# A change to a kernel

A Trainium2 kernel in raw Bass. Each change is traced through the code before it is run; then its result is given, and at the end why.

## The inputs

From the reference program:

~~~python
D_MODEL = 1024
BATCH = 1
SEQ = 256
DEPTH = 2
H_A = 8
DH_A = 128
D_CQ = 256
ROT_A = DH_A // 4
H_IDX = 8
D_IDX = 64
ROT_IDX = D_IDX // 4
TOPK_MAX = 256
Q_BLOCK = 128
ROPE_THETA = 500000.0
MAX_POS_OFFSET = 1024
N_R = 64
H_R = D_MODEL // N_R
D_R = H_R * N_R
LORA_W = 64
LORA_A = 64
LORA_V = 32
LORA_G = 128
GN_EPS = 64e-5
D_FF = ((8 * D_MODEL // 3 + 127) // 128) * 128
CONV_W = 3
LN_EPS = 1e-5
ATT_SIZES = (D_CQ, DH_A, DH_A, D_IDX, H_IDX)
RWKV_SIZES = (D_R, D_R, D_R, LORA_W, LORA_A, LORA_G)
N_ATT = sum(ATT_SIZES)
N_GATE = 2 * D_MODEL
N_RWKV = sum(RWKV_SIZES)
N_IN0 = N_ATT + N_GATE + N_RWKV
N_IN = N_IN0 + LORA_V
kernel_name = 'hybrid_dsa_rwkv7_deepnorm_trunk'
~~~

The reference program's inputs, by name, type and shape:

~~~text
x: float32 [1, 256, 1024]
positions: int32 [1, 256]
w_in0: float32 [1024, 5960]
w_in_rest: float32 [1, 1024, 5992]
b_gate: float32 [2, 2048]
g_cq: float32 [2, 256]
w_uq: float32 [2, 256, 1024]
w_iq: float32 [2, 256, 512]
g_ik: float32 [2, 64]
b_ik: float32 [2, 64]
w_oa: float32 [2, 1024, 1024]
mu_rwkv: float32 [2, 3328]
mu_vres: float32 [1, 32]
w0: float32 [2, 1024]
w2: float32 [2, 64, 1024]
a0: float32 [2, 1024]
a2: float32 [2, 64, 1024]
v0: float32 [1, 1024]
v2: float32 [1, 32, 1024]
g2: float32 [2, 128, 1024]
k_k: float32 [2, 1024]
k_a: float32 [2, 1024]
r_k: float32 [2, 16, 64]
g_lnx: float32 [2, 1024]
b_lnx: float32 [2, 1024]
w_ob: float32 [2, 1024, 1024]
w_out: float32 [2, 1024, 1024]
ln1_g: float32 [2, 1024]
ln1_b: float32 [2, 1024]
w_up: float32 [2, 1024, 5632]
conv_w: float32 [2, 3, 2816]
conv_b: float32 [2, 2816]
w_down: float32 [2, 2816, 1024]
ln2_g: float32 [2, 1024]
ln2_b: float32 [2, 1024]
~~~

## The kernel

This version passes the check below. Parts that the changes do not touch are left out, as marked.

~~~python
import math
from contextlib import ExitStack
import numpy as np
import concourse.bass as bass
from concourse import mybir
F32 = mybir.dt.float32
F32R = mybir.dt.float32r
I32 = mybir.dt.int32
U32 = mybir.dt.uint32
ALU = mybir.AluOpType
ACT = mybir.ActivationFunctionType
AX = mybir.AxisListType.X
P = 128
D = 1024
T = 256
DEPTH = 2
TT = T // P
KB = D // P
# ... lines 19 to 38 left out
GB = KB // GROUPS
# ... lines 40 to 116 left out
class Steps:
    def __init__(self, sem, names):
        self.sem, self.names, self.value, self.next = sem, names, {}, 0
# ... lines 120 to 122 left out
    def __call__(self, r, name):
        return self.sem, self.value[r, name]
    def inc(self, r, name):
        self.next += 1
        assert self.value[r, name] == self.next, (r, name, self.value[r, name], self.next)
        return self.sem, 1
def trunk(nc, x_in, pos_in, stream, lora_in, cpar_in, rpar_in, const_in, masks_in, out, x_dram, v_dram):
    ctx = ExitStack()
    with ctx:
# ... lines 132 to 139 left out
        def sem(name):
            return ctx.enter_context(nc.semaphore(name))
        ps = ctx.enter_context(nc.psum_tensor("ps", [P, 8, 512], F32))
        def bank(n):
            return ps[:, n, :]
# ... lines 145 to 153 left out
        def tok(n):
            return ps[:, n, :].rearrange("p (b t) -> p b t", t=T)
        ring = sb_or_parts("ring", [P, RING, D])
        x_tok = sb_or_parts("x_tok", [P, TT, D])
        xT = sb_or_parts("xT", [P, KB, T])
# ... lines 159 to 215 left out
        diag = [t[:, :, :].rearrange("p a b -> p (a b)") for t in (Zs, Qs)]
# ... lines 217 to 236 left out
        mix_hi = [rounded["gates"][:, KB + i, :] for i in range(KB)]
        mix_lo = [rounded["gates"][:, i, :] for i in range(KB)]
        xT_hi, xT_lo = rounded["xT"], rounded["oT"]
        xr_hi = rounded["x_tok"][:, :, :].rearrange("p a b -> p (a b)")
        xr_lo = [rounded[f"yb_hi{j}"] for j in range(2)]
        hid_hi = [words(t)[:, T * i:T * i + T] for t in ("yb_hi0", "yb_hi1", "o_hi0", "o_hi1", "nT_rb", "ak_rk") for i in range(4)]
        hid_lo = ([rounded["gates"][:, i, :] for i in range(2 * KB)] + [rounded["yb"][:, i, :] for i in range(KB)])
# ... lines 244 to 256 left out
        C = {n: const[:, CONST_AT[n]:CONST_AT[n] + w] for n, w in CONST}
        ident, stack = C["ident"], C["stack"]
        def cp(layer, name, i=0, n=1):
            a = CPAR_AT[name] + i
            return cpar[:, layer, a:a + n]
# ... lines 262 to 266 left out
        HEADS = (q64(0), q64(1))
        OTHER = (q64(1), q64(0))
        R = DEPTH * GROUPS
        L2 = range(DEPTH)
# ... lines 271 to 277 stand in the diff
        stored = sem("stored")
        x_saved = sem("x_saved")
        x_back = sem("x_back")
        v_saved = sem("v_saved")
        v_back = sem("v_back")
        zeroed = sem("zeroed")
        tables_dve = sem("tables_dve")
        kid_half = sem("kid_half")
        tables = sem("tables")
        def used(l, kind, i):
            return slot_used, SLOT_AT[l, kind, i] + 1
# ... lines 289 to 307 left out
        def x_banks(l, w):
            d = pair_at[l, ("up", 0)] if w == "U" else 0
            return d % 2, (d + 1) % 2, 6, 7
# ... lines 311 to 313 left out
        act_dense = Steps(sem("act_dense"), [sum([[n] if n[0] in shifted + ("gate",) else
                                                  [n, (n, "tanh"), (n, "hi")] if n[0] == "up" else []
                                                  for k, n in pairs if k == l], []) for l in L2])
        dve_dense = Steps(sem("dve_dense"), [sum([[n] if n[0] in shifted + ("oa", "ob") else
# ... lines 318 to 321 left out
        def by_layer(name, steps):
            return Steps(sem(name), [steps] * DEPTH)
        def by_round(name, steps):
            return Steps(sem(name), [steps] * R)
        per_layer = len(SPLITS) // DEPTH
        KB_O = KB - 2 * OA_EARLY
        act_split = by_layer("act_split", list(range(per_layer)))
        dve_split = by_layer("dve_split", list(range(per_layer)))
        parts = ["o0", "o1", "yb0", "yb1"] + [f"mix{i}" for i in range(4)]
        act_parts = by_layer("act_parts", ["xr"] + parts)
        dve_parts = by_layer("dve_parts", ["xr"] + parts + [f"x{i}" for i in range(4)])
        act_mid = by_layer("act_mid", list(range(MID_PER_LAYER)))
        dve_mid = by_layer("dve_mid", list(range(MID_PER_LAYER)))
# ... lines 335 to 343 stand in the diff
                return ["add0", "st0", "add1", "st1", "mv0", "eps0", "c0", "add2", "st2", "add3", "st3", "mv1", "eps1",
                        "n0", "c1", "n1a", "n1b"]
            return ["add0", "st0", "add1", "st1", "mv0", "eps0", "c0", "add2", "st2", "dg0", "add3", "st3", "mv1", "eps1",
# ... lines 347 to 353 stand in the diff
                          + sum([[f"lg{g}", f"pT{g}", f"o{g}"] for g in range(GROUPS)], []))
        act_att = Steps(sem("act_att"), [["p", "ssq", "cqT", "kT", "qi", "qiT"]
                                         + (["s0", "s1", "s2", "s3", "q0", "s4", "s5", "q1"] if l else
# ... lines 357 to 360 left out
        dve_att = Steps(sem("dve_att"), [["wi", "kst", "kmv"] + rope("rk") + ["cq", "kic", "ki"] + rope("rki") + rope("rqi")
# ... lines 362 to 368 left out
        pool_att = by_layer("pool_att", ["eps", "rs"])
        pe_prep = Steps(sem("pe_prep"), [(["ss", "zw", "za"] if r % GROUPS else ["zw", "za", "ss"]) + (["zv"] if r >= GROUPS else []) + ["rnT", "rnx"]
                                         for r in range(R)])
        act_prep = Steps(sem("act_prep"), [["kk2", "thw", "tha", "P", "Pp", "iP", "kt"]
                                           + (["thv"] if r >= GROUPS else []) for r in range(R)])
        dve_prep = Steps(sem("dve_prep"), [(["ss"] if r % GROUPS else []) + ["s", "cum", "cp"]
# ... lines 375 to 394 left out
                                  for c in range(NCH)], []))
        dve_y = by_round("dve_y", ["y", "m", "m2", "yc", "v8", "yr", "yb1", "yb"])
        pool_y = by_round("pool_y", ["eps", "rstd"])
# ... lines 398 to 406 stand in the diff
            sp.dma_start(pos[:, :], pos_in).then_inc(inputs_in, 16)
            sp.dma_start(flat(cpar), cpar_in).then_inc(inputs_in, 16)
            sp.dma_start(masks[:, :, :, :].rearrange("p a l c -> p (a l c)"), masks_in).then_inc(inputs_in, 16)
            def refill(n, k, wait, value):
                sp.wait_ge(wait, value)
                src = stream[n] if isinstance(n, int) else stream[bass.ds(n, 1)].rearrange("a p d -> p (a d)")
                sp.dma_start(ring[:, k, :], src).then_inc(landed[k], 16)
            def save_x():
                for t, name in enumerate(("Bn0", "Bn1b")):
                    sp.wait_ge(*dve_x(0, name))
                    sp.dma_start(x_dram[t * P:t * P + P], x_tok[:, t, :]).then_inc(x_saved, 16)
            def load_x(l):
                sp.wait_ge(*used(l, "gate", 2 * KB - 1))
                if l:
                    sp.wait_ge(x_saved, 16 * TT)
                sp.dma_start(x_tok[:, :, :], (x_dram if l else x_in).rearrange("(a p) d -> p a d", p=P)
                             ).then_inc(x_back, 16)
            between = {SLOT_AT[l, "gate", 2 * KB - 1] + RING: (lambda l=l: load_x(l)) for l in L2}
            between[SLOT_AT[1, "att", 0] + RING] = save_x
            n = RING
            while n < len(SLOTS):
# ... lines 428 to 433 left out
                wait = dve_split.sem if split else slot_used
# ... lines 435 to 438 left out
                if last > first:
                    with sp.Fori(first, last) as i:
# ... lines 441 to 445 left out
            for t, name in enumerate(("Bn0", "Bn1b")):
                sp.wait_ge(*dve_x(DEPTH - 1, name))
                sp.dma_start(out[t * P:t * P + P], x_tok[:, t, :]).then_inc(stored, 16)
            sp.wait_ge(stored, 16 * TT)
        @block.gpsimd
        def _(pool):
# ... lines 452 to 459 left out
            def norm_rows(l, w):
# ... lines 461 to 463 left out
                else:
                    pool.wait_ge(*dve_x(l, "An1b"))
# ... lines 466 to 469 left out
            def norm_rsqrt(l, w):
                for t in range(TT):
                    pool.wait_ge(*dve_x(l, f"{w}eps{t}"))
# ... lines 473 to 509 left out
        def _(pe):
# ... lines 511 to 514 left out
            def pair_pieces(l, n, rhs):
                d = pair_at[l, n]
                dst = tok(d % 2)
                def piece(b, name, k0):
                    if b == 0 and k0 == 0 and d >= 2:
                        pe.wait_ge(*pair_free(*pairs[d - 2]))
                    if (l, *name) in MID_AT:
# ... lines 522 to 526 left out
                        for kb in range(k0, k0 + 4):
                            c = slice(kb * P, kb * P + P)
                            right = o_parts(kb) if n[0] == "oa" else (xr_hi[:, kb * T:kb * T + T], xr_lo[kb // 4][:, kb % 4, :])
                            mm = product(dst[:, b, :], (hi[:, c], lo[:, c]), right, kb == 0, kb == KB - 1)
                    else:
                        w = slot(l, *name)
                        for kb in range(k0, k0 + 4):
                            mm = pe.matmul(dst[:, b, :], w[:, kb * P:kb * P + P], rhs[:, kb, :],
                                           start=(kb == 0), stop=(kb == KB - 1))
                    if k0:
                        mm.then_inc(slot_used, 1)
# ... lines 538 to 553 left out
            def split_blocks(l, n, rhs):
                d = pair_at[l, n]
                def block(b, name):
# ... lines 557 to 559 left out
                    for kb in range(KB):
                        parts = rhs(kb)
                        if n == ("up", 0) and b == 0 and kb % 2 == 0:
                            pe.wait_ge(*dve_parts(l, f"x{kb // 2}"))
                        mm = product(tok(d % 2)[:, b, :], [x[:, kb * P:kb * P + P] for x in w], parts,
# ... lines 565 to 587 stand in the diff
                    pe.wait_ge(*act_lora(l, "tanh"))
                    pe.wait_ge(lora_landed, 32 * (l + 1))
                    pe.wait_ge(*act_att(l, "qT"))
                else:
                    pe.wait_ge(*act_att(l, f"o{g - 1}"))
                for b in range(GB):
                    c = (GB * g + b) * P
                    zw = pe.matmul(tok(6)[:, b, :], lora_w[0:64, 0, c:c + P], lora[0:64, 0, :], start=True, stop=True)
                    if b == GB - 1:
                        zw.then_inc(*pe_prep.inc(r, "zw"))
                    za = pe.matmul(tok(7)[:, b, :], lora_w[64:128, 0, c:c + P], lora[64:128, 0, :], start=True, stop=True)
                za.then_inc(*pe_prep.inc(r, "za"))
            def prep_v(r):
                l, g = divmod(r, GROUPS)
                if l:
                    pe.wait_ge(*dve_par(l, "lsig"))
                    pe.wait_ge(*act_prep(r, "thw"))
                    for b in range(GB):
                        c = (GB * g + b) * P
                        mm = pe.matmul(tok(6)[:, b, :], lora_w[:, 2, c:c + P], lora[:, 2, :], start=True, stop=True)
                    mm.then_inc(*pe_prep.inc(r, "zv"))
            def prep_ss(r):
# ... lines 610 to 615 left out
                for b in range(GB):
                    for t in range(TT):
                        j = 2 * (TT * b + t)
                        mm = pe.matmul(bank(4)[:, j:j + 2], tmp[:, b, t * P:t * P + P], C["hsel"], start=True, stop=True)
                mm.then_inc(*pe_prep.inc(r, "ss"))
            def prep_rnT(r):
                pe.wait_ge(*pool_prep(r, "rn"))
                pe.transpose(bank(4)[0:8, 128:256], rn[:, :], ident).then_inc(*pe_prep.inc(r, "rnT"))
# ... lines 624 to 639 left out
            def bonus(r):
# ... lines 641 to 643 left out
                pe.matmul(bank(6), C["bones"], flat(tmp), start=True, stop=True).then_inc(*pe_bonus.inc(r, "bonus"))
# ... lines 645 to 691 left out
            def wkv(r, fill):
# ... lines 693 to 780 left out
                for c in range(NCH):
# ... lines 782 to 804 left out
                        mm = per_head(y, rb, Qs[:, b, :], u, stop=(c == 0))
                        if c:
                            mm = per_head(y, r_of, s_old[:, b, :], u, start=False)
                    mm.then_inc(*pe_wkv.inc(r, f"y{c}"))
# ... lines 809 to 828 stand in the diff
                pair(l, ("rkv", 0), xT)
                pe.wait_ge(*dve_att(l, "cq"))
                for kb in range(2):
                    for t in range(TT):
                        mm = pe.transpose(tok(6)[:, kb, t * P:t * P + P], p_tok[:, t, kb * P:kb * P + P], ident)
                mm.then_inc(*pe_att.inc(l, "cqT"))
                pe.wait_ge(*dve_att(l, "rki"))
                for t in range(TT):
                    pe.transpose(bank(7)[:, t * P:t * P + P], p_tok[:, t, C_K:C_K + DH_A], ident)
                for t in range(TT):
                    mm = pe.transpose(bank(7)[:, T + t * P:T + t * P + P],
                                      kid[:, t, :, :].rearrange("p a b -> p (a b)"), ident)
                mm.then_inc(*pe_att.inc(l, "kT"))
                def vres():
# ... lines 843 to 845 left out
                    for kb in range(KB):
                        mm = pe.matmul(tok(d % 2)[:, 0, :], w[:, kb * P:kb * P + P], xT[:, kb, :],
                                       start=(kb == 0), stop=(kb == KB - 1))
                    mm.then_inc(slot_used, 1)
                def index_queries():
                    pe.wait_ge(*act_att(l, "cqT"))
                    w = slot(l, "iq", 0)
                    for t in range(TT):
                        for kb in range(2):
                            mm = pe.matmul(bank(2 + t), cqT[:, kb, t * P:t * P + P], w[:, kb * 512:kb * 512 + 512],
                                           start=(kb == 0), stop=(kb == 1))
                    mm.then_inc(slot_used, 1)
                def queries(j):
# ... lines 859 to 861 left out
                    for t in range(TT):
                        for kb in range(2):
                            mm = pe.matmul(bank(4 + 2 * j + t), cqT[:, kb, t * P:t * P + P], w[:, kb * 512:kb * 512 + 512],
                                           start=(kb == 0), stop=(kb == 1))
                    mm.then_inc(slot_used, 1)
# ... lines 867 to 942 left out
                def token_major(kind, n, lhs, wait, w_norm):
                    def quarter(i, t, j):
                        w = slot_parts(l, kind, i)
                        wait(i)
                        return product(bank(2 + 2 * t + j), [x[:, t * P:t * P + P] for x in lhs(i)],
                                       [x[:, j * 512:j * 512 + 512] for x in w], i == 0, i == n - 1)
                    tail = range(n - NS, n)
                    for i in range(n - NS):
# ... lines 951 to 953 left out
                        mm.then_inc(slot_used, 1)
                    for i in tail:
                        for j in range(2):
                            mm = quarter(i, 0, j)
                            if i == n - 1:
                                mm.then_inc(*pe_x.inc(l, f"{w_norm}{j}"))
                    for i in tail:
                        mm = quarter(i, 1, 0)
                    mm.then_inc(*pe_x.inc(l, f"{w_norm}2"))
                    for i in tail:
# ... lines 964 to 970 stand in the diff
                token_major("down", FB, lambda i: (hid_hi[i], hid_lo[i]),
                            lambda i: pe.wait_ge(*dve_dense(l, ("up", i))), "B")
        @block.scalar
        def _(act):
            def shift_scaled(l, n, dst, blocks):
                act.wait_ge(*pair_done(l, n))
                src = tok(pair_at[l, n] % 2)
                for b, m in enumerate(blocks):
                    last = act.activation(dst[:, b, :], src[:, b, :], ACT.Identity, scale=dp("omu", m))
                last.then_inc(*act_dense.inc(l, n))
            def mids_up_to(l, end):
                for m in range(act_mid.next - l * MID_PER_LAYER, min(end, MID_PER_LAYER)):
# ... lines 983 to 987 left out
                    act.copy(mid_hi[m % NM][:, :], ring[:, n % RING, :]).then_inc(*act_mid.inc(l, m))
# ... lines 989 to 998 left out
            def gate(l, i):
                act.wait_ge(*pair_done(l, ("gate", i)))
                src = tok(pair_at[l, ("gate", i)] % 2)
                for b in range(2):
# ... lines 1003 to 1020 stand in the diff
                act.wait_ge(landed[n % RING], 16 * (n // RING + 1))
                if m >= NS:
                    act.wait_ge(*used(*SPLITS[k - NS]))
                act.copy(w_hi[m % NS], ring[:, n % RING, :]).then_inc(*act_split.inc(l, m))
# ... lines 1025 to 1027 left out
            def prep_kk(r):
# ... lines 1029 to 1032 left out
                for b in range(GB):
                    last = act.activation(tmp[:, b, :], ks[:, b, :], ACT.Square, scale=cp(l, "k_k", GB * g + b))
                last.then_inc(*act_prep.inc(r, "kk2"))
            def prep_tanh(r, what, bias, dst, src):
                g = r % GROUPS
                act.wait_ge(*pe_prep(r, {"thw": "zw", "tha": "za", "thv": "zv"}[what]))
                for b in range(GB):
                    last = act.activation(dst[:, b, :], tok(src)[:, b, :], ACT.Tanh, scale=0.5, bias=dp(bias, GB * g + b))
                last.then_inc(*act_prep.inc(r, what))
            def prep_exp(r):
                g = r % GROUPS
                act.wait_ge(*dve_prep(r, "cp"))
# ... lines 1045 to 1049 left out
                for b in range(GB):
                    last = act.activation(tmp[:, b, :], tha[:, b, :], ACT.Identity, scale=dp("hka", GB * g + b),
                                          bias=dp("omhka", GB * g + b))
# ... lines 1053 to 1056 left out
            def y_norm(r):
                l, g = divmod(r, GROUPS)
                act.wait_ge(*pe_yT(r, "yT"))
                for b in range(GB):
                    u = slice(NCH * b, NCH * b + NCH)
                    last = act.activation(yt[:, u, :], unit64(6)[:, u, :], ACT.Identity,
                                          scale=cp(l, "g_lnx", GB * g + b), bias=cp(l, "b_lnx", GB * g + b))
                last.then_inc(*act_y.inc(r, "yn"))
            def att_exp(l, g):
                act.wait_ge(*dve_att(l, f"mx{g}"))
                for j in range(4):
                    a, n = (j * T, T) if j < 2 else (2 * T + (j - 2) * P, P)
                    last = act.activation(lg[:, a:a + n], lg[:, a:a + n], ACT.Exp, bias=small[:, 32 + j:33 + j],
                                          accum_out=small[:, 36 + j:37 + j])
                last.then_inc(*act_att.inc(l, f"e{g}"))
            def att_pT(l, g):
                act.wait_ge(*pe_att(l, f"pT{g}"))
                act.copy(pT, ps[:, 6:8, 0:384]).then_inc(*act_att.inc(l, f"pT{g}"))
            def att_o(l, g):
                act.wait_ge(*pe_att(l, f"o{g}"))
                act.copy(oT[:, 2 * g:2 * g + 2, :], tok(6)).then_inc(*act_att.inc(l, f"o{g}"))
            def levels(r, lev):
                for k in range(2):
                    act.wait_ge(*pe_wkv(r, f"W{lev}{k}"))
                    act.copy(W[:, 4 * k:4 * k + 4, :], half64("W", k)).then_inc(*act_wkv.inc(r, f"W{lev}{k}"))
                    if lev > 1:
                        mids_up_to(r // GROUPS, mids_by(GAPS * (r % GROUPS) + 1 + 2 * lev + k))
                if lev == 1:
                    act.wait_ge(*pe_wkv(r, "tokK"))
                    act.copy(kt, unit64(5)).then_inc(*act_wkv.inc(r, "tokK"))
# ... lines 1087 to 1092 left out
                    act.copy(akV[:, :, :], unit64(4)).then_inc(*act_wkv.inc(r, "akV"))
                if lev == 2:
# ... lines 1095 to 1097 left out
                    act.copy(ktV[:, :, :], unit64(4)[:, 0:(NCH - 1) * GB, :]).then_inc(*act_wkv.inc(r, "ktV"))
            def chunk(r, c):
                act.wait_ge(*pe_wkv(r, f"Q{c}"))
                act.copy(Qs[:, :, :], step64(3)).then_inc(*act_wkv.inc(r, f"Q{c}"))
            for l in L2:
                r0 = GROUPS * l
# ... lines 1104 to 1118 stand in the diff
                for t in range(TT):
                    act.copy(p_tok[:, t, 0:512], bank(2 + t))
                act.copy(p_tok[:, :, 512:N_ATT], bank(4)[:, 0:T].rearrange("p (t n) -> p t n", t=TT)[:, :, 0:N_ATT - 512]
                         ).then_inc(*act_att.inc(l, "p"))
# ... lines 1123 to 1135 left out
                for kb in range(2):
                    last = act.activation(cqT[:, kb, :], tok(6)[:, kb, :], ACT.Identity, scale=cp(l, "g_cq", kb))
# ... lines 1138 to 1140 left out
                act.copy(kT[:, :], bank(7)[:, 0:T])
                act.copy(kiT[q64(0), 0, :], bank(7)[q64(0), T:2 * T])
                act.copy(kiT[q64(1), 1, :], bank(7)[q64(1), T:2 * T]).then_inc(*act_att.inc(l, "kT"))
                rkv(l, 0, 0)
                mids_up_to(l, 6)
                def index_queries():
                    act.wait_ge(*used(l, "iq", 0))
                    for t in range(TT):
                        last = act.copy(qi_tok[:, t, :], bank(2 + t))
                    last.then_inc(*act_att.inc(l, "qi"))
                def queries(j):
                    act.wait_ge(*used(l, "uq", j))
                    for t in range(TT):
                        last = act.copy(q_tok[j][:, t, :], bank(4 + 2 * j + t))
                    last.then_inc(*act_att.inc(l, f"q{j}"))
                def index_turned():
                    act.wait_ge(*pe_att(l, "qiT"))
                    for i in range(2):
                        last = act.copy(qiT[:, 2 * i:2 * i + 2, :], tok(2 + i))
                    last.then_inc(*act_att.inc(l, "qiT"))
                def scores_of(i):
# ... lines 1162 to 1164 left out
                    act.activation(rel[:, i % 2, :], bank(2 + i % 2), ACT.Relu).then_inc(*act_att.inc(l, f"s{i}"))
# ... lines 1166 to 1210 left out
                for g in range(GROUPS):
# ... lines 1212 to 1215 left out
                    act.copy(Y, stack.unsqueeze(1).broadcast_to([P, NU, CH])).then_inc(*act_wkv.inc(r, "resetY"))
# ... lines 1217 to 1223 left out
                    act.copy(Vc, unit64(6)).then_inc(*act_wkv.inc(r, "Vc"))
                    act.wait_ge(*pe_wkv(r, "tokB"))
                    act.copy(bt, unit64(7)).then_inc(*act_wkv.inc(r, "tokB"))
                    mids_up_to(l, mids_by(GAPS * g + 1))
                    for lev in range(LEVELS):
# ... lines 1229 to 1232 left out
                        if lev == 3:
# ... lines 1234 to 1236 left out
                            act.copy(gT[:, :, :], tok(7)).then_inc(*act_g.inc(r, "g"))
                            act.wait_ge(*pe_wkv(r, "rkV"))
                            act.copy(yt[:, :, :], unit64(5)).then_inc(*act_wkv.inc(r, "rkV"))
# ... lines 1240 to 1248 left out
                        if not nxt and lev == 4:
                            act.copy(o_hi[0], blocks(oT, 0, 4)).then_inc(*act_parts.inc(l, "o0"))
                    att_o(l, g)
                    if not nxt:
                        act.wait_ge(*act_att(l, f"o{g}"))
                        act.copy(o_hi[1], blocks(oT, 4, 4)).then_inc(*act_parts.inc(l, "o1"))
# ... lines 1255 to 1257 left out
                    for c in range(NCH):
                        mids_up_to(l, mids_by(GAPS * g + 13 + 3 * c))
                        for kind, i in pairs_done(g, c=c - 1):
                            if kind == "gate":
                                gate(l, i)
                            elif kind == "rkv":
# ... lines 1264 to 1276 left out
                def yb_high(j):
                    act.wait_ge(*dve_y(r0 + GROUPS - 2 + j, "yb"))
                    for i, n in YB_RUNS[j]:
                        last = act.copy(yb_hi_run(i, n), blocks(yb, i, n))
# ... lines 1281 to 1288 left out
                for i in range(4):
                    splits_up_to(l, KB_O + 2 * i + 2 + NS)
                    act.wait_ge(*dve_x(l, f"mix{i}"))
                    act.copy(rounded["gates"][:, KB + 2 * i:KB + 2 * i + 2, :], gates[:, 2 * i:2 * i + 2, :]
                             ).then_inc(*act_parts.inc(l, f"mix{i}"))
# ... lines 1294 to 1300 stand in the diff
                    if i >= 2:
                        act.wait_ge(*dve_dense(l, ("up", i - 2)))
                    c, th = conv[i % 2][:, 0, :], conv[i % 2][:, 1, :]
                    act.activation(c, tok(pair_at[l, n] % 2)[:, 0, :], ACT.Identity, scale=cp(l, "conv_w", 2 * FB + i),
                                   bias=cp(l, "conv_b", i)).then_inc(*act_dense.inc(l, n))
                    splits_up_to(l, KB_O + 2 * KB + 2 * i + 1 + NS)
                    act.wait_ge(*dve_dense(l, (n, "conv")))
                    act.activation(th, c, ACT.Tanh, scale=0.5).then_inc(*act_dense.inc(l, (n, "tanh")))
                    splits_up_to(l, KB_O + 2 * KB + 2 * i + 2 + NS)
                    act.wait_ge(*dve_dense(l, (n, "whole")))
                    act.copy(hid_hi[i], th).then_inc(*act_dense.inc(l, (n, "hi")))
                    if i == 1:
                        act.wait_ge(*dve_x(l, "An1b"))
                        act.mul(flat(x_tok), flat(x_tok), ALPHA).then_inc(*act_x.inc(l, "Bax"))
                splits_up_to(l, per_layer)
        @block.vector
        def _(dve):
            def shift_add(l, n, dst, blocks):
                dve.wait_ge(*act_dense(l, n))
                src = tok(pair_at[l, n] % 2)
                for b, m in enumerate(blocks):
                    last = dve.scalar_tensor_tensor(out=dst[:, b, 1:T], in0=src[:, b, 0:T - 1], scalar=cp(l, "mu", m),
# ... lines 1323 to 1333 left out
            def rotate(l, name, x1, x2, f0, nf, heads, out1=None, out2=None):
# ... lines 1335 to 1339 left out
                sin, cos = [sines[:, i, :, f0:f0 + nf].unsqueeze(2).broadcast_to([P, TT, heads, nf]) for i in range(2)]
# ... lines 1341 to 1347 left out
            def prep_decay(r):
# ... lines 1349 to 1355 left out
                dve.tensor_tensor(flat(dC), flat(dB), flat(dA), ALU.subtract).then_inc(*dve_prep.inc(r, "cp"))
            def prep_ss(r):
                dve.wait_ge(*pe_prep(r, "ss"))
                dve.tensor_scalar(ssm[:, :], bank(4)[:, 0:8], 1e-24, None, ALU.max).then_inc(*dve_prep.inc(r, "ss"))
# ... lines 1360 to 1362 left out
            def prep_rn(r):
                dve.wait_ge(*pe_prep(r, "rnT"))
                dve.tensor_copy(rnT[:, :], bank(4)[0:8, 128:256]).then_inc(*dve_prep.inc(r, "rnT"))
# ... lines 1366 to 1416 left out
            def masked(r, name, dst, src):
                both = const[:, CONST_AT["strict"]:CONST_AT["strict"] + 2 * CH]
                dve.tensor_tensor(dst[:, :, :, :].rearrange("p u a s -> p u (a s)"), units(src),
                                  both.unsqueeze(1).broadcast_to([P, NU, 2 * CH]), ALU.mult).then_inc(*dve_wkv.inc(r, name))
# ... lines 1421 to 1425 left out
            def turned(r, name, dst, src):
                dve.transpose(flat2(dst), flat2(src)).then_inc(*dve_wkv.inc(r, name))
# ... lines 1428 to 1496 left out
            def bonus(r):
                dve.wait_ge(*pe_bonus(r, "bonus"))
                dve.tensor_tensor(flat(bv), bank(6), flat(vs_own), ALU.mult).then_inc(*dve_bv.inc(r, "bv"))
# ... lines 1500 to 1531 left out
            def mix_rest(l, i):
                dve.wait_ge(*act_parts(l, f"mix{i}"))
                parts = rounded["gates"]
                dve.tensor_tensor(parts[:, 2 * i:2 * i + 2, :], gates[:, 2 * i:2 * i + 2, :],
                                  f32(parts[:, KB + 2 * i:KB + 2 * i + 2, :]), ALU.subtract
                                  ).then_inc(*dve_parts.inc(l, f"mix{i}"))
            def layer_norm(l, w, kind, n):
                s = 0.5 if w == "A" else 1.0
                i = 2 * l + "AB".index(w)
                dve.wait_ge(*act_x(l, f"{w}ax"))
                quarter = lambda k: x_tok[:, k // 2, 512 * (k % 2):512 * (k % 2) + 512]
                def added(k):
                    dve.wait_ge(*(pe_x(l, f"{w}{k}") if k < 3 else used(l, kind, n - 1)))
                    dve.scalar_tensor_tensor(out=quarter(k), in0=bank(2 + k), scalar=s, in1=quarter(k), op0=ALU.mult,
                                             op1=ALU.add).then_inc(*dve_x.inc(l, f"{w}add{k}"))
                    dve.wait_ge(*dve_x(l, f"{w}add{k}"))
                    dve.bn_stats(ln[:, k // 2, 6 * (k % 2):6 * (k % 2) + 6], quarter(k)).then_inc(*dve_x.inc(l, f"{w}st{k}"))
                def moments(t):
                    dve.wait_ge(*dve_x(l, f"{w}st{2 * t + 1}"))
                    dve.bn_aggr(ln[:, t, 12:14], ln[:, t, 0:12]).then_inc(*dve_x.inc(l, f"{w}mv{t}"))
                    dve.wait_ge(*dve_x(l, f"{w}mv{t}"))
                    dve.tensor_scalar(ln[:, t, 20:21], ln[:, t, 13:14], LN_EPS, None, ALU.add
                                      ).then_inc(*dve_x.inc(l, f"{w}eps{t}"))
                def centered(t):
                    dve.wait_ge(rows_landed, 32 * (i + 1))
                    dve.wait_ge(*dve_x(l, f"{w}mv{t}"))
                    dve.scalar_tensor_tensor(out=x_tok[:, t, :], in0=x_tok[:, t, :], scalar=ln[:, t, 12:13],
                                             in1=lnrow[0], op0=ALU.subtract, op1=ALU.mult).then_inc(*dve_x.inc(l, f"{w}c{t}"))
                def diagonal(t):
                    dve.wait_ge(*pool_x(l, f"{w}{t}"))
                    dve.tensor_scalar(diag[t], ident, ln[:, t, 21:22], None, ALU.mult).then_inc(*dve_x.inc(l, f"{w}dg{t}"))
                def scaled(t, name, a, b):
                    dve.wait_ge(*pool_x(l, f"{w}{t}"))
                    dve.wait_ge(*dve_x(l, f"{w}c{t}"))
# ... lines 1566 to 1572 stand in the diff
                added(1)
                moments(0)
                centered(0)
                added(2)
# ... lines 1577 to 1595 left out
                m = KB_O + 2 * KB
                splits_up_to(l, m + 1)
                banks = x_banks(l, "U")
                for i in range(4):
                    dve.wait_ge(*act_x(l, f"U{i}"))
                    for b in range(2):
                        last = dve.scalar_tensor_tensor(out=xT_lo[:, 2 * i + b, :], in0=tok(banks[i])[:, b, :],
                                                        scalar=cp(l, "ln1_b", 2 * i + b), in1=f32(xT_hi[:, 2 * i + b, :]),
# ... lines 1604 to 1606 left out
                scaled(0, "n0", 0, D)
                splits_up_to(l, m + 3)
                scaled(1, "n1a", 0, D // 2)
                scaled(1, "n1b", D // 2, D)
# ... lines 1611 to 1624 stand in the diff
            c3 = turn - c1 - c2
            magic = 1.5 * 2 ** 23
            x_columns(0)
            dve.wait_ge(inputs_in, 16 * 4)
# ... lines 1629 to 1647 left out
            for l in L2:
# ... lines 1649 to 1651 left out
                dve.tensor_scalar(dp("omu", 0, 27), cp(l, "mu", 0, 27), -1.0, 1.0, ALU.mult, ALU.add)
                for a, b, n in (("hw0", "w0", 8), ("ha0", "a0", 8), ("hv0", "v0", 8), ("hgate", "b_gate", 16), ("hka", "k_a", 8)):
                    dve.tensor_scalar(dp(a, 0, n), cp(l, b, 0, n), 0.5, None, ALU.mult)
                dve.tensor_scalar(dp("omhka", 0, 8), cp(l, "k_a", 0, 8), -0.5, 1.0, ALU.mult, ALU.add
                                  ).then_inc(*dve_par.inc(l, "dpar"))
                dve.wait_ge(*act_parts(l, "xr"))
                for j in range(2):
                    last = dve.tensor_tensor(xr_lo[j][:, :, :].rearrange("p a b -> p (a b)"), blocks(xT, 4 * j, 4),
# ... lines 1660 to 1717 left out
                def scores_of(i):
# ... lines 1719 to 1721 left out
                    for j, h in enumerate(heads):
                        wi = p_tok[:, t, C_IW + h:C_IW + h + 1]
                        src = rel[:, i % 2, j * n:j * n + n]
# ... lines 1725 to 1882 left out
                for i in range(4):
# ... lines 1884 to 1890 left out
                    dve.tensor_tensor(a, a, dst, ALU.add).then_inc(*dve_x.inc(l, f"mix{i}"))
# ... lines 1892 to 1896 left out
                for i in range(FB):
                    n = ("up", i)
                    c, th = conv[i % 2][:, 0, :], conv[i % 2][:, 1, :]
                    src = tok(pair_at[l, n] % 2)
# ... lines 1901 to 1995 left out
~~~

## The check

Each version is built for the chip and then run in the instruction-level simulator with its race detector on. The run must end, and the outputs must be finite and agree with the reference within bounds. A version can fail by a data race, a semaphore race, a deadlock, NaN or inf, wrong values, a read of memory that it has not written, or a refusal by the build. The simulator fills memory that was never written with NaN and refuses most reads of bytes that still belong to an earlier tile.

## Change 1, to the kernel above

~~~diff
--- before.py
+++ after.py
@@ -271,7 +271,7 @@
         lv = range(1, LEVELS)
         landed = [sem(f"slot{i}_landed") for i in range(RING)]
         slot_used = sem("slot_used")
-        x_in_sbuf = sem("x_in_sbuf")
+        x_in_sbuf = [sem(f"x_half{t}_in_sbuf") for t in range(TT)]
         inputs_in = sem("inputs_in")
         lora_landed = sem("lora_landed")
         rows_landed = sem("rows_landed")
@@ -335,9 +335,9 @@
         mid_last = mid_gaps()
         def mids_by(gap):
             return sum(n <= gap for n in mid_last) + NM
-        pe_x = by_layer("pe_x", [f"T{i}" for i in range(4)] + [f"A{k}" for k in range(3)]
+        pe_x = by_layer("pe_x", [f"T{t}{i}" for t in range(TT) for i in range(4)] + [f"A{k}" for k in range(3)]
                         + [f"U{i}" for i in range(4)] + [f"B{k}" for k in range(3)])
-        act_x = by_layer("act_x", ["T0", "T2"] + ["Aax"] + [f"U{i}" for i in range(4)] + ["Bax"])
+        act_x = by_layer("act_x", [f"T0{i}" for i in range(4)] + ["T10", "T12"] + ["Aax"] + [f"U{i}" for i in range(4)] + ["Bax"])
         dve_par = by_layer("dve_par", ["dpar", "lsig"])
         def norm_steps(l, w):
             if l == DEPTH - 1 and w == "B":
@@ -347,7 +347,7 @@
                     "c1", "dg1", "n0", "n1a", "n1b"]
         dve_x = Steps(sem("dve_x"), [[f"mix{i}" for i in range(4)] + [w + n for w in "AB" for n in norm_steps(l, w)]
                                      for l in L2])
-        dve_xT = by_layer("dve_xT", ["T1", "T3"])
+        dve_xT = by_layer("dve_xT", ["T11", "T13"])
         act_lora = by_layer("act_lora", ["tanh"])
         pool_x = by_layer("pool_x", ["A0", "A1", "B0", "B1"])
         pe_att = by_layer("pe_att", ["cqT", "kT", "qiT"] + [f"s{i}" for i in range(6)] + ["qT"]
@@ -398,9 +398,9 @@
         block = ctx.enter_context(nc.Block())
         @block.sync
         def _(sp):
-            sp.dma_start(x_tok[:, 0, :], x_in[0:P]).then_inc(x_in_sbuf, 16)
-            sp.dma_start(ident, const_in[:, 0:P]).then_inc(x_in_sbuf, 16)
-            sp.dma_start(x_tok[:, 1, :], x_in[P:T]).then_inc(x_in_sbuf, 16)
+            sp.dma_start(x_tok[:, 0, :], x_in[0:P]).then_inc(x_in_sbuf[0], 16)
+            sp.dma_start(ident, const_in[:, 0:P]).then_inc(x_in_sbuf[0], 16)
+            sp.dma_start(x_tok[:, 1, :], x_in[P:T]).then_inc(x_in_sbuf[1], 16)
             for n in range(RING):
                 sp.dma_start(ring[:, n, :], stream[n]).then_inc(landed[n], 16)
             sp.dma_start(const[:, P:NCONST], const_in[:, P:NCONST]).then_inc(inputs_in, 16)
@@ -565,23 +565,26 @@
                                      kb == 0, kb == KB - 1)
                     mm.then_inc(slot_used, 1)
                 return [lambda b=b, name=name: block(b, name) for b, name in enumerate(pair_slots(n))]
-            def transposed_x(l, w):
+            def turned_half(l, w, t):
                 banks = x_banks(l, w)
-                for t in range(TT):
-                    if w == "U":
-                        pe.wait_ge(*dve_x(l, f"Adg{t}"))
-                    elif l:
-                        pe.wait_ge(*dve_x(l - 1, f"Bdg{t}"))
-                    for i in range(4):
-                        for b in range(2):
-                            dst = tok(banks[i])[:, b, t * P:t * P + P]
-                            src = x_tok[:, t, (2 * i + b) * P:(2 * i + b + 1) * P]
-                            if w == "T" and l == 0:
-                                mm = pe.transpose(dst, src, ident)
-                            else:
-                                mm = pe.matmul(dst, src, diag[t], start=True, stop=True)
-                        if t:
-                            mm.then_inc(*pe_x.inc(l, f"{w}{i}"))
+                if w == "U":
+                    pe.wait_ge(*dve_x(l, f"Adg{t}"))
+                elif l:
+                    pe.wait_ge(*dve_x(l - 1, f"Bdg{t}"))
+                else:
+                    pe.wait_ge(x_in_sbuf[t], 16 * (2 - t))
+                for i in range(4):
+                    for b in range(2):
+                        dst = tok(banks[i])[:, b, t * P:t * P + P]
+                        src = x_tok[:, t, (2 * i + b) * P:(2 * i + b + 1) * P]
+                        if w == "T" and l == 0:
+                            mm = pe.transpose(dst, src, ident)
+                        else:
+                            mm = pe.matmul(dst, src, diag[t], start=True, stop=True)
+                    if w == "T":
+                        mm.then_inc(*pe_x.inc(l, f"T{t}{i}"))
+                    elif t:
+                        mm.then_inc(*pe_x.inc(l, f"U{i}"))
             def prep_1(r):
                 l, g = divmod(r, GROUPS)
                 if g == 0:
@@ -809,20 +812,28 @@
                     if g + 1 < GROUPS and c == 0:
                         prep_rnx(r + 1)
                     fill(16 + 3 * c)
-            pe.wait_ge(x_in_sbuf, 16 * 3)
             for l in L2:
-                transposed_x(l, "T")
-                for c in range(5):
+                turned_half(l, "T", 0)
+                def att_half(c, t):
                     w = slot(l, "att", c)
                     n = min(P, N_ATT - c * P)
+                    dst = bank(2 + t)[:, c * P:c * P + n] if c < 4 else bank(4)[:, t * P:t * P + n]
+                    for kb in range(KB):
+                        if c == 0 and kb % 2 == 0:
+                            by_dve = t and kb // 2 % 2
+                            pe.wait_ge(*(dve_xT if by_dve else act_x)(l, f"T{t}{kb // 2}"))
+                        mm = pe.matmul(dst, xT[:, kb, t * P:t * P + P], w[:, kb * P:kb * P + n],
+                                       start=(kb == 0), stop=(kb == KB - 1))
+                    if t:
+                        mm.then_inc(slot_used, 1)
+                for c in range(2):
+                    att_half(c, 0)
+                turned_half(l, "T", 1)
+                for c in range(2):
+                    att_half(c, 1)
+                for c in range(2, 5):
                     for t in range(TT):
-                        dst = bank(2 + t)[:, c * P:c * P + n] if c < 4 else bank(4)[:, t * P:t * P + n]
-                        for kb in range(KB):
-                            if c == 0 and t == 0 and kb % 2 == 0:
-                                pe.wait_ge(*(dve_xT if kb // 2 % 2 else act_x)(l, f"T{kb // 2}"))
-                            mm = pe.matmul(dst, xT[:, kb, t * P:t * P + P], w[:, kb * P:kb * P + n],
-                                           start=(kb == 0), stop=(kb == KB - 1))
-                    mm.then_inc(slot_used, 1)
+                        att_half(c, t)
                 if l == 0:
                     pe.wait_ge(inputs_in, 16 * 4)
                 pair(l, ("lora", 0), xT)
@@ -964,7 +975,8 @@
                         quarter(i, 1, 1).then_inc(slot_used, 1)
                 token_major("out", KB, lambda i: (mix_hi[i], mix_lo[i]),
                             lambda i: pe.wait_ge(*dve_parts(l, f"mix{i // 2}")), "A")
-                transposed_x(l, "U")
+                for t in range(TT):
+                    turned_half(l, "U", t)
                 for i in range(FB):
                     for block in split_blocks(l, ("up", i), lambda kb: (xT_hi[:, kb, :], xT_lo[:, kb, :])):
                         block()
@@ -1003,18 +1015,26 @@
                     last = act.activation(gates[:, 2 * i + b, :], src[:, b, :], ACT.Tanh, scale=0.5,
                                           bias=dp("hgate", 2 * i + b))
                 last.then_inc(*act_dense.inc(l, ("gate", i)))
-            def xT_out(l, w):
-                banks = x_banks(l, w)
-                for i in (0, 2) if w == "T" else range(4):
-                    act.wait_ge(*pe_x(l, f"{w}{i}"))
-                    dst, src = xT if w == "T" else xT_hi, tok(banks[i])
-                    if w == "T" and l == 0:
-                        last = act.copy(dst[:, 2 * i:2 * i + 2, :], src)
-                    else:
-                        for b in range(2):
-                            beta = cp(l, "ln1_b", 2 * i + b) if w == "U" else cp(l - 1, "ln2_b", 2 * i + b)
-                            last = act.activation(dst[:, 2 * i + b, :], src[:, b, :], ACT.Identity, bias=beta)
-                    last.then_inc(*act_x.inc(l, f"{w}{i}"))
+            def xT_out(l):
+                banks = x_banks(l, "T")
+                for t in range(TT):
+                    for i in (0, 2) if t else range(4):
+                        act.wait_ge(*pe_x(l, f"T{t}{i}"))
+                        dst, src = xT[:, 2 * i:2 * i + 2, t * P:t * P + P], tok(banks[i])[:, :, t * P:t * P + P]
+                        if l == 0:
+                            last = act.copy(dst, src)
+                        else:
+                            for b in range(2):
+                                last = act.activation(dst[:, b, :], src[:, b, :], ACT.Identity,
+                                                      bias=cp(l - 1, "ln2_b", 2 * i + b))
+                        last.then_inc(*act_x.inc(l, f"T{t}{i}"))
+            def xU_out(l):
+                for i in range(4):
+                    act.wait_ge(*pe_x(l, f"U{i}"))
+                    for b in range(2):
+                        last = act.activation(xT_hi[:, 2 * i + b, :], tok(x_banks(l, "U")[i])[:, b, :], ACT.Identity,
+                                              bias=cp(l, "ln1_b", 2 * i + b))
+                    last.then_inc(*act_x.inc(l, f"U{i}"))
             def split_hi(l, m):
                 k = l * per_layer + m
                 n = SLOT_AT[SPLITS[k]]
@@ -1104,15 +1124,15 @@
                 if l:
                     act.wait_ge(v_saved, 16 * GROUPS)
                     act.dma_start(flat(vf), v_dram[0]).then_inc(v_back, 16)
-                xT_out(l, "T")
+                xT_out(l)
                 if l == 0:
                     act.wait_ge(tables, 1)
                     act.activation(sines[:, 0, :, :], ang[:, 0, :, :], ACT.Sin)
                     act.activation(sines[:, 1, :, :], ang[:, 1, :, :], ACT.Sin).then_inc(tables, 1)
                 if l:
                     act.wait_ge(x_saved, 16 * TT)
-                act.wait_ge(*act_x(l, "T2"))
-                act.wait_ge(*dve_xT(l, "T3"))
+                act.wait_ge(*act_x(l, "T12"))
+                act.wait_ge(*dve_xT(l, "T13"))
                 act.copy(xr_hi, flat(xT)).then_inc(*act_parts.inc(l, "xr"))
                 mids_up_to(l, NM)
                 act.wait_ge(*used(l, "att", 4))
@@ -1294,7 +1314,7 @@
                 act.wait_ge(x_back, 16 * (l + 1))
                 act.mul(flat(x_tok), flat(x_tok), ALPHA).then_inc(*act_x.inc(l, "Aax"))
                 splits_up_to(l, KB_O + 2 * KB + NS)
-                xT_out(l, "U")
+                xU_out(l)
                 for i in range(FB):
                     n = ("up", i)
                     act.wait_ge(*pair_done(l, n))
@@ -1566,7 +1586,7 @@
                     if w == "A":
                         dve.wait_ge(*pe_x(l, "U3"))
                     elif l + 1 < DEPTH:
-                        dve.wait_ge(*pe_x(l + 1, f"T{0 if t == 0 else 3}"))
+                        dve.wait_ge(*pe_x(l + 1, f"T{t}3"))
                     dve.scalar_tensor_tensor(out=x_tok[:, t, a:b], in0=x_tok[:, t, a:b], scalar=ln[:, t, 21:22],
                                              in1=lnrow[1][:, a:b], op0=ALU.mult, op1=ALU.add).then_inc(*dve_x.inc(l, w + name))
                 added(0)
@@ -1611,14 +1631,14 @@
                 splits_up_to(l, m + NS)
             def x_columns(l):
                 for i in (1, 3):
-                    dve.wait_ge(*pe_x(l, f"T{i}"))
-                    dst, src = xT[:, 2 * i:2 * i + 2, :], tok(x_banks(l, "T")[i])
+                    dve.wait_ge(*pe_x(l, f"T1{i}"))
+                    dst, src = xT[:, 2 * i:2 * i + 2, P:T], tok(x_banks(l, "T")[i])[:, :, P:T]
                     if l == 0:
                         last = dve.tensor_copy(dst, src)
                     else:
-                        beta = cp(l - 1, "ln2_b", 2 * i, 2).unsqueeze(2).broadcast_to([P, 2, T])
+                        beta = cp(l - 1, "ln2_b", 2 * i, 2).unsqueeze(2).broadcast_to([P, 2, P])
                         last = dve.tensor_tensor(dst, src, beta, ALU.add)
-                    last.then_inc(*dve_xT.inc(l, f"T{i}"))
+                    last.then_inc(*dve_xT.inc(l, f"T1{i}"))
             turn = 2 * math.pi
             c1 = 6.28125
             c2 = 0.0019340515136718750
~~~

### Trace

1. Hunks in order.
   - `x_in_sbuf` becomes two semaphores.
   - `pe_x` names become T00..T03, T10..T13. `act_x` gets T00..T03, T10, T12. `dve_xT` gets T11, T13.
   - SP: x half 0 and `ident` increment `[0]`; half 1 increments `[1]`.
   - PE: `transposed_x` becomes `turned_half(l, w, t)`, on banks `x_banks`.
   - PE main: the wait for 48 is removed. The order becomes half 0, att 0-1 for t=0, half 1, att 0-1 for t=1, then att 2-4. Banks 2, 3, 4.
   - PE: U is called for both halves.
   - ACT: `xT_out` works by half, and `xU_out` is split off. The `xr` waits and the U call are renamed.
   - DVE: `scaled` waits on `T{t}3`. `x_columns` copies columns P:T only.

2. Input semaphores. `pe.wait_ge(x_in_sbuf[t], 16 * (2 - t))` gives 32 for t=0 and 16 for t=1. Semaphore `[0]` receives two DMAs, 32 in all, so only both complete can meet 32; `[1]` receives 16 in all. The Trainium skill's DMA page warns that an intermediate value of a shared semaphore says nothing about which bytes landed; both waits here are at full totals. `ident` is covered before the first transpose. Half 1 of `x_tok` is first read after the second wait. The removed wait for 48 guarded exactly these three transfers.

3. Step counters. `Steps.inc` asserts the order.
   - PE in a layer: `T00..T03`, `T10..T13`, then A0..A2 in `token_major`, U0..U3 from `elif t:`, B0..B2. This matches the list, with 8+3+4+3 = 18 per layer.
   - ACT: t=0 takes `range(4)`, t=1 takes `(0, 2)`, then Aax, U0..U3, Bax. That is 12 per layer, as listed.
   - DVE: T11, T13, as listed.
   - `slot_used` is incremented only at t=1: att 0, 1, 2, 3, 4 in that order, so `used(l, "att", 4)` keeps its meaning.

4. Does PE write a bank with half 1 while ACT reads half 0 from it? With d=0 the T banks are 0, 1, 6, 7, and both halves share each bank. `att_half(0, 0)` has `by_dve = 0`, so kb = 0, 2, 4, 6 wait for act_x T00, T01, T02, T03. All four ACT reads are complete before `turned_half(l, "T", 1)` issues. During half 0 itself, ACT reads bank i after T0i, while PE has moved on to other banks and then bank 2. No shared bank at any time.

5. Half 1: PE writes banks 0, 1, 6, 7 in turn. ACT reads 0 and 6 after T10, T12; DVE reads 1 and 7 after T11, T13. Each reader starts after both blocks of its bank are written, and the two readers use different banks. ACT's earlier reads of banks 1 and 7 finished before PE wrote half 1 there. PE next goes to banks 2 and 3. `att_half(0, 1)` waits at kb=0 act T10, kb=2 dve T11, kb=4 act T12, kb=6 dve T13, before `pair(l, ("lora", 0), xT)` and the later writes to banks 6 and 7.

6. Do the start flags damage data? A start clears bits over the whole bank, not data. Each transpose is a single matmul, so the half 0 data survive. In bank 2 the group for c=0 ends at kb=7 before c=1 starts; bank 3 is the same. No two groups are open in one bank.

7. Layer 1, banks 2 and 3 written earlier than before. PE may write bank 2 after only Bdg0. The norm order puts add0, add1, add2, st2 before dg0, so banks 2, 3, 4 have been read; add3 reads bank 5. Bank 3 is written only after `Bdg1`. The early matmuls touch bank 2 alone, so nothing meets add3.

8. In-place update of `x_tok` and `diag`. `scaled(0, "n0")` waits for pe_x(l+1, T03), the last matmul reading half 0. n1a and n1b wait for T13. Centring of half 1 overlaps PE reads of half 0 only, on different bytes. `diag[0]` and `diag[1]` are separate buffers, written by dg0 and dg1 before their halves.

9. Can that cycle? DVE issues dg1, n0 (needs T03), then n1a (needs T13). T13 needs att 0-1 for t=0, hence act T00..T03 of layer 1 and the two weight slots. ACT's printed steps before `xT_out` in layer 1 wait only on `v_saved`; none waits on Bn0 or Bn1b. Weights: `save_x`, which waits for Bn1b, sits before the load of slot att0 + RING, so att 0..RING-1 were requested earlier, given RING of at least 2. RING's value is in lines left out, but `range(RING)` slots serve the up pairs and the `% RING` splits. PE then reaches half 1 once Bdg1 exists, which precedes n0 on DVE. Chain open.

10. xT writers and readers. At layer 0, ACT writes all 8 blocks in columns 0:128, blocks 0, 1, 4, 5 in 128:256, and DVE writes blocks 2, 3, 6, 7 there. Total coverage: 8 blocks by 256 columns. Readers: att t=0 has waited for T00..T03, att t=1 for T10..T13. The `xr` copy waits for act T12 (cumulative over T00..T12) and dve T13. DVE's xr remainder waits for `xr`, so ACT's new columns of blocks 2, 3, 6, 7 are ordered.

11. Is ACT's earlier overwrite of xT at layer 1 safe? Old readers are the `up` matmuls through `xT_hi`, and DVE's low-part calculation. T00 follows the up matmuls on PE; the Trainium skill's TensorE page states that matmuls start and complete in program order. The DVE reads precede Bdg0 in DVE's queue and feed the up matmuls that PE has completed. The xr copy over `x_tok` follows dve T13, hence PE's T13, and for layer 1 also `x_saved`.

12. Shapes. `dst` and `src` in `xT_out` are [128, 2, 128]; beta is [128, 2, 128] from two columns; the biases are [128, 1]. c=4 gives n = 584 - 512 = 72, at columns t*128 of bank 4, unchanged. ACT and DVE may both read PSUM and write SBUF. Repeated `slot(l, "att", c)` calls come before that slot's release; the body of `slot` is left out, so only its evident wait-and-view role is used.

13. U path. t=0 waits Adg0, t=1 Adg1, increments at t=1 only; `xU_out` writes the same blocks with `ln1_b`. Equivalent to the old code. No old name remains in the printed lines; left-out lines cannot be checked.

14. Weighing. The riskiest access is PE writing half 1 into banks that ACT has been reading; it is closed by `pe.wait_ge(*(dve_xT if by_dve else act_x)(l, f"T{t}{kb // 2}"))` at t=0. The new cross-layer chain through Bn1b and T13 also stays acyclic. No fault was found, so the forecast is a pass.

Verdict before the run: it passes the check (chance of passing: 90 in 100).

### Result

The version passed the check. It also gave the right result on a Trainium2 chip.

## Why change 1 passed

A near version failed with a semaphore race:

~~~text
SemaphoreRace: PE (I-399) waits for semaphore $105 x_in_sbuf >= 32, which can be met by SP (I-52) (incremented it to 16), SP (I-53) (incremented it to 32) and also by SP (I-53) (incremented it to 32), SP (I-54) (incremented it to 48): on hardware the wait may pass after either.
~~~

From that version to this one:

~~~diff
--- before.py
+++ after.py
@@ -272,5 +272,5 @@
         landed = [sem(f"slot{i}_landed") for i in range(RING)]
         slot_used = sem("slot_used")
-        x_in_sbuf = sem("x_in_sbuf")
+        x_in_sbuf = [sem(f"x_half{t}_in_sbuf") for t in range(TT)]
         inputs_in = sem("inputs_in")
         lora_landed = sem("lora_landed")
@@ -399,7 +399,7 @@
         @block.sync
         def _(sp):
-            sp.dma_start(x_tok[:, 0, :], x_in[0:P]).then_inc(x_in_sbuf, 16)
-            sp.dma_start(ident, const_in[:, 0:P]).then_inc(x_in_sbuf, 16)
-            sp.dma_start(x_tok[:, 1, :], x_in[P:T]).then_inc(x_in_sbuf, 16)
+            sp.dma_start(x_tok[:, 0, :], x_in[0:P]).then_inc(x_in_sbuf[0], 16)
+            sp.dma_start(ident, const_in[:, 0:P]).then_inc(x_in_sbuf[0], 16)
+            sp.dma_start(x_tok[:, 1, :], x_in[P:T]).then_inc(x_in_sbuf[1], 16)
             for n in range(RING):
                 sp.dma_start(ring[:, n, :], stream[n]).then_inc(landed[n], 16)
@@ -573,5 +573,5 @@
                     pe.wait_ge(*dve_x(l - 1, f"Bdg{t}"))
                 else:
-                    pe.wait_ge(x_in_sbuf, 16 * (2 + t))
+                    pe.wait_ge(x_in_sbuf[t], 16 * (2 - t))
                 for i in range(4):
                     for b in range(2):
~~~

The change lets PE start on the first half of x before the second half has landed. The easiest place to break is the wait ahead of the layer-0 transposes. In the near version all three SP transfers raised one `x_in_sbuf`, and PE waited for `16 * (2 + t)`: 32, then 48. The message says that 32 can be met by I-52 with I-53, or by I-53 with I-54. The counts 16, 32 and 48 follow the order in which SP issues its three transfers, so these are half 0, `ident` and half 1, and PE could transpose half 0 before it had landed.

The passing version puts half 0 and `ident` on `x_in_sbuf[0]` and half 1 on `x_in_sbuf[1]`, and waits with `pe.wait_ge(x_in_sbuf[t], 16 * (2 - t))`: 32, then 16. Each is the full total of its semaphore. The rule comes from the message and from the Trainium skill's DMA page: DMAs finish independently, so a partial count names no transfer when an increment it leaves out is ordered neither after the wait nor after the increments it counts. The old wait for 48 was also a full total.

The other risk is PE writing half 1 into banks 0, 1, 6 and 7 while ACT reads half 0. `att_half(0, 0)` has `by_dve` false, so it waits for ACT's `T00` to `T03` before `turned_half(l, "T", 1)`.

The trace in hindsight. The forecast was right. Step 2 decided it: totals of 32 on `[0]` and 16 on `[1]`, each waited for in full, the very point on which the near version failed. Recounting gives 18 PE and 12 ACT steps per layer, and a last att block of 584 - 512 = 72 columns.

Step 4 closes the shared banks by the ACT waits, and steps 7 to 9 follow the cross-layer order. The pass settles for the checker the doubts about `RING` in step 9, the body of `slot` in step 12 and old names in step 13, all of which rested on left-out lines. Correct output on the chip was reported for this version; no chip run of the near version is shown.

To carry over. When a kernel that waited for all DMAs on one semaphore starts to wait for only some of them, check that each wait equals the full total of its own semaphore, or that every increment it leaves out is ordered after the wait or after the increments it counts. When work is halved within a PSUM bank, check that the readers of the first half finish before the second half is written, or start only after it is written.
